# A change to a kernel

A Trainium2 kernel in raw Bass. Each change is traced through the code before it is run; then its result is given, and at the end why.

## The inputs

From the reference program:

~~~python
D_MODEL = 1024
BATCH = 1
SEQ = 256
DEPTH = 2
CTX_LEN = 256
GRID_W = 64
N_HEADS = 8
QK_NOPE = 64
QK_ROPE = 32
QK_DIM = QK_NOPE + QK_ROPE
V_DIM = 64
Q_LORA = 384
KV_LORA = 256
ROPE_BASE = 10000.0
Q_BLOCK = 128
ATTN_W = N_HEADS * V_DIM
ATTN_SCALE = QK_DIM ** -0.5
POOL_WINDOWS = (2, 4, 8, 16)
POOL_GROUPS = 4
POOL_GC = 128
POOL_W = POOL_GROUPS * POOL_GC
FFT_GROUPS = 4
FFT_GC = 128
FFT_W = FFT_GROUPS * FFT_GC
N_BRANCH = 3
OFF_Q = 0
OFF_KV = OFF_Q + Q_LORA
OFF_KR = OFF_KV + KV_LORA
OFF_POOL = OFF_KR + QK_ROPE
OFF_FFT = OFF_POOL + POOL_W
OFF_GATE = OFF_FFT + FFT_W
IN_COLS = OFF_GATE + N_BRANCH * D_MODEL
D_FF = 2816
N_EXPERTS = 8
TOP_K = 2
D_FF_EXPERT = 2816
N_DENSE = (DEPTH + 1) // 2
N_MOE = DEPTH // 2
EPS = 1e-6
kernel_name = "hybrid_mla_pool_fourier_moe_dit"
_drawn_inputs = setup_inputs
def setup_inputs(seed: int = 0) -> dict:
    key = jax.random.key(seed)
    ks = iter(jax.random.split(key, 40))
    D = D_MODEL
    def nrm(shape, scale):
        return jax.random.normal(next(ks), shape, jnp.float32) * scale
    def gain(shape):
        return 1.0 + nrm(shape, 0.02)
    return {
        'x': nrm((BATCH, SEQ, D), 1.0),
        'c': nrm((BATCH, D), 1.0),
        'ctx': nrm((BATCH, CTX_LEN, D), 1.0),
        'c_ctx': nrm((D,), 1.0),
        'w_mod': nrm((DEPTH, D, 6 * D), 0.5 * D ** -0.5),
        'b_mod': nrm((DEPTH, 6 * D), 0.02),
        'g_norm1': gain((DEPTH, D)),
        'w_in': nrm((DEPTH, D, IN_COLS), D ** -0.5),
        'b_gate': nrm((DEPTH, N_BRANCH * D), 0.02),
        'g_q': gain((DEPTH, Q_LORA)),
        'w_uq': nrm((DEPTH, Q_LORA, N_HEADS, QK_DIM), Q_LORA ** -0.5),
        'g_kv': gain((DEPTH, KV_LORA)),
        'w_ukv': nrm((DEPTH, KV_LORA, N_HEADS, QK_NOPE + V_DIM), KV_LORA ** -0.5),
        'w_pool': nrm((DEPTH, POOL_GROUPS, POOL_GC, POOL_GC), POOL_GC ** -0.5),
        's_pool': 1.0 + nrm((DEPTH, POOL_W), 0.1),
        'w_oa': nrm((DEPTH, ATTN_W, D), ATTN_W ** -0.5),
        'w_ob': nrm((DEPTH, POOL_W, D), POOL_W ** -0.5),
        'w_oc': nrm((DEPTH, FFT_W, D), FFT_W ** -0.5),
        'w_out': nrm((DEPTH, D, D), D ** -0.5),
        'g_norm2': gain((DEPTH, D)),
        'ffn_w1': nrm((N_DENSE, D, D_FF), D ** -0.5),
        'ffn_w3': nrm((N_DENSE, D, D_FF), D ** -0.5),
        'ffn_w2': nrm((N_DENSE, D_FF, D), D_FF ** -0.5),
        'moe_router': nrm((N_MOE, D, N_EXPERTS), D ** -0.5),
        'moe_bias': nrm((N_MOE, N_EXPERTS), 0.01),
        'moe_w1': nrm((N_MOE, N_EXPERTS, D, D_FF_EXPERT), D ** -0.5),
        'moe_w3': nrm((N_MOE, N_EXPERTS, D, D_FF_EXPERT), D ** -0.5),
        'moe_w2': nrm((N_MOE, N_EXPERTS, D_FF_EXPERT, D), D_FF_EXPERT ** -0.5),
        'g_final': gain((D,)),
    }
def setup_inputs(seed=0):
    import zlib
    import numpy as np
    out = dict(_drawn_inputs(seed))
    spreads = {}
    factors = {'ctx': 3.38,
     'g_norm1': 5.706,
     'b_gate': 8.0,
     'g_q': 8.0,
     'g_kv': 8.0,
     'g_norm2': 3.626,
     'moe_bias': 3.604,
     'g_final': 2.732}
    for name, (base, spread) in spreads.items():
        noise = np.random.default_rng([zlib.crc32(name.encode()), seed]).standard_normal(out[name].shape)
        drawn = base * np.exp(spread * noise) if base else spread * noise
        out[name] = __import__('jax').numpy.asarray(drawn.astype(out[name].dtype))
    for name, factor in factors.items():
        out[name] = (out[name] * factor).astype(out[name].dtype)
    return out
~~~

## The kernel

This version passes the check below. Parts that the changes do not touch are left out, as marked.

~~~python
import concourse.bass as bass
from concourse import mybir
from concourse.alu_op_type import AluOpType as ALU
ACT = mybir.ActivationFunctionType
F32 = mybir.dt.float32
F32R = mybir.dt.float32r
I32 = mybir.dt.int32
U32 = mybir.dt.uint32
AX = mybir.AxisListType.X
P = 128
D = 1024
KD = D // P
SEQ = 256
T = 2 * SEQ
DEPTH = 2
HEADS = 8
NOPE = 64
ROPE = 32
# ... lines 19 to 22 left out
KQ = Q_LORA // P
KKV = KV_LORA // P
SCALE = float(QK) ** -0.5
GROUPS = 4
PAD = 8
# ... lines 28 to 30 left out
BRANCHES = 3
FF = 2816
NF = FF // P
EXPERTS = 8
EPS = 1e-6
MODS = 6 * KD
SPLIT_BLOCKS = 16
# ... lines 38 to 44 stand in the diff
UP_FIRST = 12
DOWN = [list(range(UP_FIRST)), list(range(UP_FIRST, NF))]
USLOTS = UP_FIRST
CW = 256
CHUNKS = FF // CW
STEPS = ("ga", "gb", "w")
UNITS = len(STEPS) * CHUNKS
PAIR = 2
SLOTS = 128
MOE_UNITS = EXPERTS * UNITS + 1
# ... lines 55 to 57 left out
def split_stream():
    tiles = []
    for layer in range(DEPTH):
        tiles += [(("in", layer, j), KD) for j in range(NT)]
        tiles += [(("gate", layer, m), KD) for m in range(KD * BRANCHES)]
        tiles += [(("out", layer, j), KD) for j in range(KD)]
        if layer == 0:
            for half, ks in enumerate(DOWN):
                tiles += [((name, i), KD) for i in ks for name in ("upg", "upu")]
                tiles += [(("down", half, j), len(ks)) for j in range(KD)]
    return tiles
class Walk:
    def __init__(self):
        self.first, at, ends = {}, 0, set()
        for key, n in split_stream():
# ... lines 73 to 77 left out
        self.units = at // SPLIT_BLOCKS
# ... lines 79 to 81 left out
        self.number = {b: n + 1 for n, b in enumerate(self.marks)}
    def tile(self, *key):
        return self.number[self.first[key + ("end",)]]
    def unit(self, u):
# ... lines 86 to 99 stand in the diff
    "in_evac": NT - 1, "kr": 4, "lsq": KKV + KQ, "lss": KKV + KQ, "lvar": 2, "lstd": 2, "lrstd": 2, "lnorm": KKV + KQ,
    "fa_full": 2 * GROUPS, "fg": 2 * GROUPS, "fb_full": 2 * GROUPS, "br_c": 2 * GROUPS,
    "pads": 1, "win": sum(g + 3 for g in range(GROUPS)), "mixed": GROUPS, "pool_full": GROUPS, "br_b": GROUPS,
    "v_full": T // P, "v_sb": T // P, "qk_full": HEADS, "qk_rows": 2 * HEADS, "q_rope": 3 * HEADS,
# ... lines 104 to 110 stand in the diff
    "e_in": 16 * PASS_UNITS // STAGE, "e_hi_done": PASS_UNITS, "e_lo_done": PASS_UNITS, "e_used": PASS_UNITS,
    "et": _CHUNKS, "em": _CHUNKS, "eu": _CHUNKS + 2, "tr_full": _CHUNKS + 1, "ehT_hi": _CHUNKS + 1, "ehT_lo": _CHUNKS + 1,
# ... lines 113 to 116 left out
def load_order(walk, direct_at):
    out, seen = [], set()
    def add(item):
        if item not in seen:
            seen.add(item)
            out.append(item)
# ... lines 123 to 139 stand in the diff
            add(("d", direct_at[key]))
        for m in range(KD * BRANCHES):
            tile("gate", layer, m)
            add(("d", direct_at[("proj", layer, m // 2)]))
        for j in range(KD):
            tile("out", layer, j)
        if layer == 0:
            for half, ks in enumerate(DOWN):
# ... lines 148 to 157 stand in the diff
    walk = Walk()
    direct = direct_stream()
    direct_at = {key: n for n, key in enumerate(direct)}
    base = -(-nc.sbuf_base // 32) * 32
    end = nc.sbuf_usable_end
    class Region:
        def __init__(self, at):
            self.at = at
        def take(self, name, shape, dtype=F32):
            size = 4
            for n in shape[1:]:
                size *= n
            t = nc.alloc_sbuf_tensor_at(name, shape, dtype, offset=self.at)
            self.at = -(-(self.at + size) // 32) * 32
            assert self.at <= end, (name, self.at - end)
            return t
    fixed = Region(base)
    xT = fixed.take("xT", [P, KD, T])
    ones = fixed.take("ones", [P, P])
    ident = fixed.take("ident", [P, P])
    iota = fixed.take("iota", [P, P])
    before = fixed.take("before", [P, P])
    cond_in = fixed.take("cond_in", [P, KD, 2])
    cond_t = fixed.take("cond_t", [P, KD, 2])
    cond = fixed.take("cond", [P, KD, 2])
    mod = fixed.take("mod", [P, DEPTH, 2, MODS])
    b_mod = fixed.take("b_mod", [P, DEPTH, MODS])
    gains = fixed.take("gains", [P, 2 * DEPTH + 1, KD])
# ... lines 186 to 191 left out
    router = fixed.take("router", [P, KD, EXPERTS])
    r_bias = fixed.take("r_bias", [P, EXPERTS])
    stat = fixed.take("stat", [P, 4, 4])
    phase = fixed.at
    dense = Region(phase)
    stage = dense.take("stage", [P, 3, SPLIT_BLOCKS * P])
# ... lines 198 to 205 stand in the diff
    inv_n = dense.take("inv_n", [P, GROUPS, SEQ])
    free = dense.at
    mixer = Region(free)
# ... lines 209 to 213 left out
    early = Region(mixer.at)
# ... lines 215 to 225 left out
    gate = late.take("gate", [P, 2, T])
    gm = late.take("gm", [P, T])
    nr = Region(free)
    sq = nr.take("sq", [P, 2, T])
    var = nr.take("var", [P, T])
    std = nr.take("std", [P, T])
# ... lines 232 to 237 stand in the diff
    ff = Region(free)
    u_hi = ff.take("u_hi", [P, USLOTS, T], F32R)
# ... lines 240 to 252 left out
    y_hi = ex.take("y_hi", [P, D], F32R)
    y_lo = ex.take("y_lo", [P, D], F32R)
# ... lines 255 to 274 left out
    ps = [nc.alloc_psum_tensor(f"ps{b}", [P, 512], F32) for b in range(8)]
# ... lines 276 to 279 left out
    def S(name):
        if name not in sems:
            sems[name] = nc.alloc_semaphore(name)
# ... lines 283 to 290 stand in the diff
            return S("v_full"), earlier("v_full", layer) + T // P
        if kind == "head":
            return S("qk_full"), earlier("qk_full", layer) + 2 * (rest[0] + 1)
# ... lines 294 to 300 left out
    def items(layer):
        tiles = range(4) if layer == 0 else (2, 3)
        return [(h, q, SEQ if q < 2 else T) for h in range(HEADS) for q in tiles]
# ... lines 304 to 308 left out
    def nth(tag):
        return [t for t, _ in norms].index(tag)
    def x_done(tag):
        return {
# ... lines 313 to 336 stand in the diff
            if n >= DIRECT:
                s, v = direct_used(n - DIRECT)
                sp.wait_ge(s, v)
            sp.dma_start(dw[:, n % DIRECT, :, :], A["direct"][n]).then_inc(S(f"direct_in{n % DIRECT}"), 16)
        def load_split(u):
# ... lines 342 to 348 stand in the diff
                load_split(n)
        def experts(p):
            if p == 1:
                sp.wait_ge(S("x_add"), KD * (EXPERTS + 1))
            def load(v0, w, at):
                sp.wait_ge(S("e_lo_done"), passed("e_lo_done", p) + v0 + (w + 1))
                sp.dma_start(estage[:, w % STAGE, :], at).then_inc(S(f"e_in{w % STAGE}"), 16)
# ... lines 356 to 360 left out
            for v in range(EXPERTS * UNITS + 1, PASS_UNITS):
                sp.wait_ge(S("e_lo_done"), passed("e_lo_done", p) + (v + 1))
                sp.sem_inc(S(f"e_in{v % STAGE}"), 16)
        experts(0)
        sp.wait_ge(S("most_ready"), 1)
# ... lines 366 to 368 left out
        sp.wait_ge(S("out_ready"), KD)
        sp.dma_start(A["out"], o_fin[:, :, :]).then_inc(S("out_written"), 16)
        sp.wait_ge(S("out_written"), 16)
    @block.scalar
    def _(act):
        split_at = [0]
        def split_hi(upto):
            while split_at[0] < min(upto, walk.units):
                u = split_at[0]
                act.wait_ge(S(f"split_in{u % 3}"), 16 * (u // 3 + 1))
                if u >= DENSE_SPLIT:
                    act.wait_ge(S("walked"), walk.unit(u - DENSE_SPLIT))
# ... lines 381 to 383 left out
        def norm(tag, first):
            n = T - first
            for k in range(KD):
# ... lines 387 to 390 left out
                act.activation(sq[:, k % 2, 0:n], xT[:, k, first:T], ACT.Square).then_inc(S("norm_sq"), 1)
            act.wait_ge(S("norm_var"), 1 * nth(tag) + 1)
            act.activation(std[:, 0:n], var[:, 0:n], ACT.Sqrt).then_inc(S("norm_std"), 1)
            if tag == "fin":
                for k in range(KD):
                    act.wait_ge(S("norm_nt"), KD * nth("fin") + k + 1)
                    act.activation(o_fin[:, k, :], nt[:, k % 2, 0:n], ACT.Copy,
                                   scale=gains[:, 2 * DEPTH, k:k + 1]).then_inc(S("out_ready"), 1)
# ... lines 399 to 403 left out
            def hi(k):
                act.wait_ge(S("norm_hf"), 2 * KD * nth(tag) + len(parts) * (k + 1))
                act.activation(h_hi[:, k, first:T], hslot(k, n), ACT.Copy).then_inc(S("norm_hhi"), 1)
            act.wait_ge(S("norm_coef"), 2 * nth(tag) + 2)
# ... lines 408 to 418 left out
        act.wait_ge(S("cond_in"), 16)
        act.activation(cond_t[:, :, :], cond_in[:, :, :], ACT.Tanh, scale=0.5).then_inc(S("cond_t"), 1)
        for layer in range(DEPTH):
            lc = c0(layer)
            norm(f"n1_{layer}", 0)
            for j, name in enumerate(TILES):
# ... lines 425 to 430 left out
                if name.startswith("kv"):
                    dst = pkv[:, int(name[2]), a:T]
# ... lines 433 to 541 left out
        def experts(p):
# ... lines 543 to 573 left out
            with act.Fori(0, EXPERTS // PAIR) as e2:
# ... lines 575 to 577 left out
                for w in range(PAIR * UNITS):
                    x, c, kind = w // UNITS, w % UNITS // 3, STEPS[w % 3]
# ... lines 580 to 594 left out
            act.sem_inc(S("e_hi_done"), PASS_UNITS - EXPERTS * UNITS - SPLIT)
# ... lines 596 to 603 left out
    def _(dve):
# ... lines 605 to 612 left out
        def norm(tag, first):
            n = T - first
            dve.wait_ge(S("norm_ss"), KD * nth(tag) + KD)
            dve.tensor_scalar(var[:, 0:n], ps[6][:, 0:n], 1.0 / D, EPS, ALU.mult, ALU.add).then_inc(S("norm_var"), 1)
# ... lines 617 to 624 left out
            for k in range(KD):
# ... lines 626 to 630 left out
                dve.tensor_tensor(nt[:, k % 2, 0:n], xT[:, k, first:T], rstd[:, 0:n], ALU.mult).then_inc(S("norm_nt"), 1)
# ... lines 632 to 634 left out
                lo(KD - 2)
                lo(KD - 1)
# ... lines 637 to 659 stand in the diff
            lc = c0(layer)
            norm(f"n1_{layer}", 0)
            for j, name in enumerate(TILES):
# ... lines 663 to 668 stand in the diff
                        .then_inc(S("kr"), 1)
                    dve.wait_ge(S("kr"), earlier("kr", layer) + 2)
                    dve.tensor_tensor(kT[64:96, 0, :], kT[64:96, 0, :], kT[64:96, 1, :], ALU.add)\
# ... lines 672 to 680 left out
                if name == "fft2":
# ... lines 682 to 686 left out
                    for i in range(KKV + KQ):
                        s0 = 0 if i < KKV else lc
                        rows = pkv[:, i, :] if i < KKV else pq[:, i - KKV, s0:T]
                        gain = g_kv[:, layer, i:i + 1] if i < KKV else g_q[:, layer, i - KKV:i - KKV + 1]
                        if i in (0, KKV):
# ... lines 692 to 701 stand in the diff
                    dve.wait_ge(S("fb_full"), earlier("fb_full", layer) + n + 1)
                    if n == 0:
# ... lines 704 to 706 left out
            todo = items(layer)
# ... lines 708 to 719 left out
            def row_max(n):
                _, _, keys = todo[n]
# ... lines 722 to 726 left out
            def normalise(n):
                _, _, keys = todo[n]
# ... lines 729 to 749 left out
            for m in range(KD * BRANCHES):
# ... lines 751 to 753 left out
                dve.wait_ge(S("gate"), earlier("gate", layer) + m + 1)
# ... lines 755 to 760 left out
                else:
                    if b == 1 and j >= 1:
                        dve.wait_ge(S("y_sum"), earlier("y_sum", layer) + j)
                    dve.scalar_tensor_tensor(gm[:, 0:T - lc], gate[:, m % 2, 0:T - lc], 1.0, o, ALU.add, ALU.mult)\
                        .then_inc(S("o_used"), 1)
# ... lines 766 to 771 stand in the diff
                    .then_inc(S("y_lo"), 1)
            for j in range(KD):
                split_lo(walk.units_up_to("out", layer, j) + 1)
                dve.wait_ge(S("walked"), walk.tile("out", layer, j))
                for s in streams(layer):
                    at = s * SEQ
                    ins = dve.scalar_tensor_tensor(xT[:, j, at:at + SEQ], ps[4 + j % 2][:, at - lc:at - lc + SEQ],
# ... lines 779 to 784 stand in the diff
            norm(f"n2_{layer}", lc)
            if layer == 0:
                for half, ks in enumerate(DOWN):
                    for i in ks:
# ... lines 789 to 795 left out
                        dve.wait_ge(S("walked"), walk.tile("upu", i))
                        if i >= 2:
                            dve.wait_ge(S("u_hi"), i - 1)
                        dve.scalar_tensor_tensor(fu[:, i % 2, :], fm[:, :], 0.5, ps[2 + i % 2][:, :], ALU.mult, ALU.mult)\
                            .then_inc(S("fu"), 1)
                        split_lo(walk.units_up_to("upu", i) + 2)
# ... lines 802 to 807 stand in the diff
                        if half == 1:
                            dve.wait_ge(S("x_ffn"), j + 1)
                        for s in (0, 1):
                            at = s * SEQ
                            ins = dve.scalar_tensor_tensor(xT[:, j, at:at + SEQ], ps[4 + j % 2][:, at:at + SEQ],
# ... lines 813 to 818 stand in the diff
                coefs(1, 1)
        chain = [0]
# ... lines 821 to 825 left out
        for t in range(2):
# ... lines 827 to 833 left out
            dve.tensor_tensor(mask[:, t, :], rt_one[:, t, 0, :], rt_one[:, t, 1, :], ALU.add).then_inc(S("mask"), 1)
# ... lines 835 to 850 left out
        def experts(p):
# ... lines 852 to 857 left out
            def select(e, x, first=False):
                if not first:
                    dve.wait_ge(S("st_full"), passed("st_full", p) + e + x)
                for t in range(2):
                    at = posm[:, p, t, 0:1] if first else posm[:, p, t, bass.ds(e + x, 1)]
                    dve.tensor_scalar(sel[:, t, :], iota[:, :], at, None, ALU.is_equal).then_inc(S("sel"), 1)
# ... lines 864 to 872 left out
            def rows_lo(e, x):
                slot = w_slot[:, (x - 1) % 2:(x - 1) % 2 + 1]
                dve.wait_ge(S("w_slot"), passed("w_slot", p) + e + (x + 1))
                for f in range(2):
                    dve.wait_ge(S("y_hi_e"), passed("y_hi_e", p) + e * 2 + (2 * x + f + 1))
                    dve.scalar_tensor_tensor(y_lo[:, f * 512:f * 512 + 512], ps[3 + f][:, :], slot,
                                             y_hi[:, f * 512:f * 512 + 512], ALU.mult, ALU.subtract).then_inc(S("y_lo_e"), 1)
            def add_rows(e, x, k4):
                dve.wait_ge(S("sc_full"), passed("sc_full", p) + e * 4 + (4 * x + k4 + 5))
                for i in range(2):
                    kk = 2 * k4 + i
                    dve.scalar_tensor_tensor(xT[:, kk, SEQ:T], ps[5 + k4 % 2][:, i * SEQ:(i + 1) * SEQ],
                                             mod[:, 1, 1, 5 * KD + kk:5 * KD + kk + 1], xT[:, kk, SEQ:T],
                                             ALU.mult, ALU.add).then_inc(S("x_add"), 1)
# ... lines 887 to 896 left out
            with dve.Fori(0, EXPERTS // PAIR) as e2:
# ... lines 898 to 900 left out
                for w in range(PAIR * UNITS):
                    x, c, kind = w // UNITS, w % UNITS // 3, STEPS[w % 3]
# ... lines 903 to 926 left out
            dve.sem_inc(S("e_lo_done"), PASS_UNITS - EXPERTS * UNITS - SPLIT)
# ... lines 928 to 934 left out
        dve.sem_inc(S("experts_done"), 1)
# ... lines 936 to 944 stand in the diff
            def step(ins):
# ... lines 946 to 951 stand in the diff
                src = rows
                for a in range(g + 1):
                    reach = 1 << a
                    start = (2 << a) - 1
                    dst = win[:, a % 2, s0:2, :]
# ... lines 957 to 959 left out
                dst = win[:, (g + 1) % 2, s0:2, 0:SEQ]
                for s in range(s0, 2):
                    step(pool.tensor_tensor(win[:, (g + 1) % 2, s, 0:SEQ], win[:, g % 2, s, at:at + SEQ], inv_n[:, g, :], ALU.mult))
                if g == 0:
                    pool.wait_ge(S("lnorm"), earlier("lnorm", layer) + KKV + KQ)
# ... lines 965 to 970 stand in the diff
        def block_passes(out, key, k, rhs_hi, rhs_lo, first, last):
            b = at[0]
            assert walk.first[key] + k == b or k < 0
# ... lines 974 to 984 left out
        def direct_unit(key):
# ... lines 986 to 1005 stand in the diff
            for j, name in enumerate(TILES):
# ... lines 1007 to 1016 left out
                if name == "fft0":
                    for i in range(KKV + KQ):
                        s0 = 0 if i < KKV else lc
                        first, last = i in (0, KKV), i in (KKV - 1, KKV + KQ - 1)
# ... lines 1021 to 1030 stand in the diff
                if n == 0:
                    pe.wait_ge(S("in_evac"), earlier("in_evac", layer) + 5 + GROUPS)
# ... lines 1033 to 1054 left out
            slot = direct_unit(("pool", layer))
            for g in range(GROUPS):
                pe.wait_ge(S("mixed"), earlier("mixed", layer) + g + 1)
                if g < 2:
                    pe.wait_ge(S("br_c"), earlier("br_c", layer) + len(todo))
# ... lines 1060 to 1063 left out
            slot = direct_unit(("v", layer))
            pe.wait_ge(S("lnorm"), earlier("lnorm", layer) + KKV + KQ)
            pe.wait_ge(S("fg"), earlier("fg", layer) + len(todo))
# ... lines 1067 to 1075 left out
            def head(h):
                slot = direct_unit(("head", layer, h // 2))
                if h == 0:
                    pe.wait_ge(S("in_evac"), earlier("in_evac", layer) + NT - 1)
# ... lines 1080 to 1100 left out
            def turn(n):
                _, _, keys = todo_a[n]
# ... lines 1103 to 1110 left out
            def values(n):
                h, q, keys = todo_a[n]
                pe.wait_ge(S("pT"), earlier("pT", layer) + n + 1)
                if n % per == 0:
                    if h < 2:
                        pe.wait_ge(S("mods"), 4)
# ... lines 1117 to 1132 left out
            for m in range(KD * BRANCHES):
# ... lines 1134 to 1137 left out
                else:
                    pe.wait_ge(S("gate"), earlier("gate", layer) + m - 1)
                for k in range(KD):
                    block_passes(ps[m % 2][:, 0:T - lc], ("gate", layer, m), k, h_hi[:, k, lc:T], h_lo[:, k, lc:T], k == 0, k == KD - 1)
                slot = direct_unit(("proj", layer, m // 2))
# ... lines 1143 to 1145 left out
                else:
                    pe.wait_ge(S("o_used"), earlier("o_used", layer) + m - 1)
# ... lines 1148 to 1153 stand in the diff
                else:
                    pe.wait_ge(S("x_mix"), earlier("x_mix", layer) + j - 1)
                for k in range(KD):
# ... lines 1157 to 1162 stand in the diff
                    for i in ks:
                        if i < 2:
                            pe.wait_ge(S("o_used"), KD * BRANCHES)
                        else:
                            pe.wait_ge(S("fu"), i - 1)
                        for w, key in enumerate(("upg", "upu")):
                            for k in range(KD):
# ... lines 1170 to 1177 stand in the diff
                        else:
                            pe.wait_ge(S("x_ffn"), KD * half + j - 1)
                        if j == 0:
# ... lines 1181 to 1187 stand in the diff
                ins = pe.matmul(ps[7][:, t * 8:t * 8 + 8], hslot(k, SEQ)[:, t * P:(t + 1) * P], router[:, k, :], start=(k == 0), stop=(k == KD - 1))
        ins.then_inc(S("lg_full"), 1)
        pe.wait_ge(S("norm_hlo"), KD * nth("n2_1") + KD)
        for n in range(8):
# ... lines 1192 to 1194 left out
            else:
                pe.wait_ge(S("gate"), earlier("gate", 1) + KD * BRANCHES)
# ... lines 1197 to 1205 left out
        pe.matmul(ps[7][:, 48:56], ones[:, :], mask[:, 1, :], start=False, stop=True).then_inc(S("cnt_full"), 1)
        pe.wait_ge(S("htok"), 8)
        pe.wait_ge(S("most_ready"), 1)
        def experts(p):
# ... lines 1210 to 1212 left out
            else:
                pe.sem_inc(S("sc_full"), 4)
# ... lines 1215 to 1256 left out
            def down(c_, pc, c, v0, w):
                hi, lo = split_unit(v0, w)
                pe.wait_ge(S("ehT_lo"), passed("ehT_lo", p) + c_ + (pc + 2))
                for i in range(2):
                    a_hi, a_lo = ehT_hi[:, pc % 2, i, :], ehT_lo[:, pc % 2, i, :]
                    first, last = c == 0 and i == 0, c == CHUNKS - 1 and i == 1
# ... lines 1263 to 1324 left out
def _blocks(w):
    k, c = w.shape[0] // P, w.shape[1] // P
    return w.reshape(k, P, c, P).transpose(0, 2, 1, 3)
def _constants():
    import numpy as np
    t = np.arange(SEQ)
    half = ROPE // 2
# ... lines 1332 to 1335 left out
    rope = np.zeros((P, T), np.float32)
# ... lines 1337 to 1343 left out
    dft_c = np.concatenate([np.cos(a), np.sin(a)], axis=1) / np.sqrt(P)
    b = 2 * np.pi * np.outer(t, t) / SEQ
    dft_l = np.stack([np.cos(b), -np.sin(b)], axis=1) / np.sqrt(SEQ)
    dft_l = dft_l.reshape(2, P, 2, SEQ).transpose(1, 0, 2, 3)
    inv_n = np.zeros((P, GROUPS, SEQ), np.float32)
# ... lines 1349 to 1352 left out
    out = {
        "ones": np.ones((P, P)), "ident": np.eye(P), "iota": np.tile(np.arange(P), (P, 1)),
# ... lines 1355 to 1357 left out
def layout(i):
# ... lines 1359 to 1374 left out
        at = {"kv": off_kv, "q": 0, "fft": off_fft, "pool": off_pool}[name[:-1]] + g * P
        return w[:, at:at + P]
    split = []
    for key, _ in split_stream():
        kind = key[0]
# ... lines 1380 to 1387 left out
        elif kind in ("upg", "upu"):
# ... lines 1389 to 1394 left out
    split = np.concatenate(split, axis=0)
    split = split.reshape(-1, SPLIT_BLOCKS, P, P).transpose(0, 2, 1, 3).reshape(-1, P, SPLIT_BLOCKS * P)
    direct = []
# ... lines 1398 to 1406 stand in the diff
            unit[:] = v.transpose(1, 0, 2).reshape(P, DIRECT_BLOCKS, P)
        elif kind == "head":
# ... lines 1409 to 1415 left out
        else:
            for x in range(2):
                j, b = divmod(2 * key[2] + x, BRANCHES)
# ... lines 1419 to 1424 stand in the diff
    down = i["moe_w2"][0].reshape(EXPERTS, CHUNKS, 2, P, D).transpose(0, 1, 3, 2, 4).reshape(EXPERTS * CHUNKS, P, 2 * D)
    moe = np.zeros((MOE_UNITS, P, 2 * D), np.float32)
    moe[0:-1:3] = up[:, :, 0].reshape(EXPERTS * CHUNKS, P, 2 * D)
# ... lines 1428 to 1430 left out
    gains = np.concatenate([np.stack([i["g_norm1"], i["g_norm2"]], axis=1).reshape(2 * DEPTH, D), i["g_final"][None]], axis=0)
    x = np.concatenate([i["ctx"][0], i["x"][0]], axis=0)
    out = {
        "x": cols(x).transpose(0, 2, 1), "cond": cols(np.stack([i["c_ctx"], i["c"][0]], axis=0)).transpose(0, 2, 1),
        "b_mod": cols(i["b_mod"]), "gains": cols(gains), "b_gate": cols(i["b_gate"]), "s_pool": cols(i["s_pool"]),
# ... lines 1436 to 1442 stand in the diff
    import concourse.bacc as bacc
    import numpy as np
# ... lines 1445 to 1453 left out
~~~

## The check

Each version is built for the chip and then run in the instruction-level simulator with its race detector on. The run must end, and the outputs must be finite and agree with the reference within bounds. A version can fail by a data race, a semaphore race, a deadlock, NaN or inf, wrong values, a read of memory that it has not written, or a refusal by the build. The simulator fills memory that was never written with NaN and refuses most reads of bytes that still belong to an earlier tile.

## Change 1, to the kernel above

~~~diff
--- before.py
+++ after.py
@@ -38,7 +38,7 @@
 DIRECT_BLOCKS = 8
 STAGE = 6
 SPLIT = 3
-DIRECT = 4
+DIRECT = 2
 DENSE_SPLIT = 2
 TILES = ["kv0", "kv1", "kr", "q0", "q1", "q2"] + [f"fft{g}" for g in range(GROUPS)] + [f"pool{g}" for g in range(GROUPS)]
 NT = len(TILES)
@@ -86,14 +86,42 @@
         return self.number[SPLIT_BLOCKS * (u + 1) - 1]
     def units_up_to(self, *key):
         return self.first[key + ("end",)] // SPLIT_BLOCKS + 1
+EARLY_MODS = 2 * KD
+GC = 512
+GT = GC // P
+GROUP_UNITS = KD // 2
+MOD_GROUPS = [(0, g) for g in range(EARLY_MODS // GT, MODS // GT)] + [(1, g) for g in range(MODS // GT)]
+def mod_streams(layer, g):
+    return (1,) if layer == 1 and g >= 2 * KD // GT else (0, 1)
+def mod_plan():
+    plan = {("in", 0, j): 1 for j in range(12)}
+    plan |= {("gate", 0, m): 1 for m in range(2, 22)}
+    plan |= {("out", 0, j): 1 for j in range(KD)}
+    plan |= {("upu", i): 2 for i in range(UP_FIRST)}
+    plan |= {("down", 0, j): 1 for j in range(KD)}
+    plan |= {("upu", i): 1 for i in range(UP_FIRST, UP_FIRST + 8)}
+    return plan
+MOD_FLUSH = [("in", 0, NT - 1), ("gate", 0, KD * BRANCHES - 1), ("upu", NF - 1)]
+def sum_plan():
+    tiles = [key for key, _ in split_stream()]
+    plan, done, at = {}, 0, 0
+    for key in tiles:
+        at += mod_plan().get(key, 0)
+        upto = (at if key in MOD_FLUSH else at - 3) // GROUP_UNITS
+        if upto > done:
+            plan[key] = list(range(done, upto))
+            done = upto
+    assert done == len(MOD_GROUPS)
+    return plan
+def flushed(n):
+    tiles = [key for key, _ in split_stream()]
+    return sum(len(v) for key, v in sum_plan().items() if tiles.index(key) <= tiles.index(MOD_FLUSH[n]))
 def direct_stream():
-    out = [("mod", 0, j) for j in range(MODS)]
+    out = []
     for layer in range(DEPTH):
         out += [("pool", layer), ("v", layer)]
         out += [("head", layer, n) for n in range(HEADS // 2)]
         out += [("proj", layer, n) for n in range(KD * BRANCHES // 2)]
-        if layer == 0:
-            out += [("mod", 1, j) for j in range(MODS)]
     return out
 _ITEMS = HEADS * T // P
 FIRST_LAYER = {
@@ -104,7 +132,7 @@
     "s_full": _ITEMS, "max": _ITEMS, "neg_max": _ITEMS, "prob": _ITEMS, "rden": _ITEMS, "pn": _ITEMS,
     "t_full": _ITEMS, "pT": _ITEMS, "pv": _ITEMS, "br_a": HEADS,
     "gate": KD * BRANCHES, "o_full": KD * BRANCHES, "o_used": KD * BRANCHES, "y_part": KD, "y_sum": KD,
-    "y_hi": KD, "y_lo": KD, "x_mix": KD, "mods": 4,
+    "y_hi": KD, "y_lo": KD, "x_mix": KD, "mods": 6,
 }
 _CHUNKS, _GATHERS = EXPERTS * CHUNKS, EXPERTS + 1
 FIRST_PASS = {
@@ -123,17 +151,9 @@
     def tile(*key):
         for u in range(walk.first[key] // SPLIT_BLOCKS, walk.first[key + ("end",)] // SPLIT_BLOCKS + 1):
             add(("s", u))
-    def mods(layer, first, last):
-        for j in range(first, last):
-            add(("d", direct_at[("mod", layer, j)]))
-    mods(0, 0, 2 * KD)
     for layer in range(DEPTH):
         for j in range(NT):
             tile("in", layer, j)
-            if layer == 0:
-                mods(0, 2 * KD + 2 * j, 2 * KD + 2 * j + 2)
-        if layer == 0:
-            mods(0, 2 * KD + 2 * NT, MODS)
         for m in range(2 * DENSE_SPLIT):
             tile("gate", layer, m)
         for key in [("pool", layer), ("v", layer)] + [("head", layer, n) for n in range(HEADS // 2)]:
@@ -148,10 +168,8 @@
                 for i in ks:
                     tile("upg", i)
                     tile("upu", i)
-                    mods(1, 2 * i, 2 * i + 2)
                 for j in range(KD):
                     tile("down", half, j)
-            mods(1, 2 * NF, MODS)
     assert len(out) == walk.units + len(direct_at)
     return out
 def build(nc, A):
@@ -198,8 +216,11 @@
     whi = dense.take("whi", [P, DENSE_SPLIT, SPLIT_BLOCKS, P], F32R)
     wlo = dense.take("wlo", [P, DENSE_SPLIT, SPLIT_BLOCKS, P], F32R)
     dw = dense.take("dw", [P, DIRECT, DIRECT_BLOCKS, P])
+    mw_a = Region(dense.at).take("mw_a", [P, EARLY_MODS // 2, KD, P])
     h_hi = dense.take("h_hi", [P, KD, T], F32R)
     h_lo = dense.take("h_lo", [P, KD, T], F32R)
+    gw = dense.take("gw", [P, 2, 2, GC])
+    acc = dense.take("acc", [P, 2, 2, GC])
     rope = dense.take("rope", [P, T])
     dft_c = dense.take("dft_c", [P, 2 * P])
     dft_l = dense.take("dft_l", [P, 2, 2, SEQ])
@@ -232,6 +253,7 @@
     rstd = nr.take("rstd", [P, T])
     nt = nr.take("nt", [P, 2, T])
     hf = nr.take("hf", [P, KD, SEQ])
+    mw_b = Region(nr.at).take("mw_b", [P, EARLY_MODS // 2, KD, P])
     lr = Region(free)
     lsq = lr.take("lsq", [P, 2, T])
     lstd = lr.take("lstd", [P, 2, T])
@@ -283,8 +305,6 @@
         return sems[name]
     def direct_used(n):
         kind, layer, *rest = direct[n]
-        if kind == "mod":
-            return S("mod_tile"), MODS * layer + rest[0] + 1
         if kind == "pool":
             return S("pool_full"), earlier("pool_full", layer) + GROUPS
         if kind == "v":
@@ -313,24 +333,35 @@
             "n1_0": (S("x_in"), 16), "n2_0": (S("x_mix"), KD), "n1_1": (S("x_ffn"), 2 * KD),
             "n2_1": (S("x_mix"), 2 * KD), "fin": None,
         }[tag]
-    CONSTS = 17
+    EARLY_CONSTS = 7
+    TABLES = 9
+    FLUSH_TILES = [EARLY_MODS, EARLY_MODS + GT * flushed(0), MODS]
     ctx_block = nc.Block()
     block = ctx_block.__enter__()
     @block.sync
     def _(sp):
         small = [
-            (cond_in, A["cond"]), (ones, A["ones"]), (b_mod, A["b_mod"]), (gains, A["gains"]),
+            (ones, A["ones"]), (b_mod, A["b_mod"]), (gains, A["gains"]),
             (b_gate, A["b_gate"]), (s_pool, A["s_pool"]), (g_q, A["g_q"]), (g_kv, A["g_kv"]),
-            (router, A["router"]), (r_bias, A["r_bias"]), (ident, A["ident"]), (iota, A["iota"]),
-            (before, A["before"]), (rope, A["rope"]), (dft_c, A["dft_c"]), (dft_l, A["dft_l"]),
-            (inv_n, A["inv_n"]),
         ]
-        assert len(small) == CONSTS
+        tables = [
+            (rope, A["rope"]), (dft_c, A["dft_c"]), (dft_l, A["dft_l"]), (inv_n, A["inv_n"]), (ident, A["ident"]),
+            (router, A["router"]), (r_bias, A["r_bias"]), (iota, A["iota"]), (before, A["before"]),
+        ]
+        assert len(small) == EARLY_CONSTS and len(tables) == TABLES
         def load_small(t, a):
             full = tuple(slice(None) for _ in t.shape)
             return sp.dma_start(t[full], a)
-        load_small(*small[0]).then_inc(S("cond_in"), 16)
+        load_small(cond_in, A["cond"]).then_inc(S("cond_in"), 16)
+        load_small(*small[0]).then_inc(S("consts"), 16)
+        def load_early_mods(q):
+            for j in range(4 * q, 4 * q + 4):
+                dst = (mw_a, mw_b)[j // (EARLY_MODS // 2)][:, j % (EARLY_MODS // 2), :, :]
+                sp.dma_start(dst, A["early"][j]).then_inc(S(f"early_in{q}"), 16)
+        load_early_mods(0)
         sp.dma_start(xT[:, :, :], A["x"]).then_inc(S("x_in"), 16)
+        for q in range(1, EARLY_MODS // 4):
+            load_early_mods(q)
         for t, a in small[1:]:
             load_small(t, a).then_inc(S("consts"), 16)
         def load_direct(n):
@@ -342,7 +373,10 @@
             if u >= 3:
                 sp.wait_ge(S("lo_done"), u - 2)
             sp.dma_start(stage[:, u % 3, :], A["split"][u]).then_inc(S(f"split_in{u % 3}"), 16)
-        for kind, n in load_order(walk, direct_at):
+        for at, (kind, n) in enumerate(load_order(walk, direct_at)):
+            if at == 3:
+                for t, a in tables:
+                    load_small(t, a).then_inc(S("tables"), 16)
             if kind == "d":
                 load_direct(n)
             else:
@@ -637,23 +671,47 @@
         def coefs(layer, i):
             for s in (0, 1):
                 at = (3 * i + 1) * KD
+                if (layer, i, s) == (1, 1, 0):
+                    dve.sem_inc(S("norm_coef"), 1)
+                    continue
                 dve.scalar_tensor_tensor(coef[:, 2 * layer + i, s, :], mod[:, layer, s, at:at + KD], 1.0,
                                          gains[:, 2 * layer + i, :], ALU.add, ALU.mult)\
                     .then_inc(S("norm_coef"), 1)
         def mods(layer, first, last):
-            dve.wait_ge(S("mod_tile"), MODS * layer + last)
             rows = ps[7][:, 0:2 * MODS].rearrange("p (j s) -> p j s", s=2)
             for s in (0, 1):
-                dve.tensor_tensor(mod[:, layer, s, first:last], rows[:, first:last, s], b_mod[:, layer, first:last],
+                upto = min(last, 2 * KD) if layer == 1 and s == 0 else last
+                dve.tensor_tensor(mod[:, layer, s, first:upto], rows[:, first:upto, s], b_mod[:, layer, first:upto],
                                   ALU.add).then_inc(S("mods"), 1)
+        group_unit = [0]
+        def mod_units(*key):
+            for _ in range(mod_plan().get(key, 0)):
+                u = group_unit[0]
+                n, quarter = divmod(u, GROUP_UNITS)
+                dve.wait_ge(S(f"group_in{u % 2}"), 16 * (u // 2 + 1))
+                if quarter == 0 and n >= 2:
+                    dve.wait_ge(S("mod_sum"), n - 1)
+                for half in range(2):
+                    k = 2 * quarter + half
+                    if k > 0:
+                        dve.wait_ge(S("acc_step"), KD * n + k)
+                    for s in mod_streams(*MOD_GROUPS[n]):
+                        dst, w, c = acc[:, n % 2, s, :], gw[:, u % 2, half, :], cond_t[:, k, s:s + 1]
+                        if k == 0:
+                            ins = dve.tensor_scalar(dst, w, c, None, ALU.mult)
+                        else:
+                            ins = dve.scalar_tensor_tensor(dst, w, c, dst, ALU.mult, ALU.add)
+                    ins.then_inc(S("acc_step"), 1)
+                group_unit[0] += 1
         dve.wait_ge(S("cond_t"), 1)
         dve.scalar_tensor_tensor(cond[:, :, :], cond_t[:, :, :], 1.0, cond_in[:, :, :], ALU.add, ALU.mult)\
             .then_inc(S("cond"), 1)
         dve.wait_ge(S("cond"), 1)
         dve.tensor_scalar(cond_t[:, :, :], cond[:, :, :], 0.5, None, ALU.mult).then_inc(S("cond"), 1)
-        dve.wait_ge(S("consts"), 16 * (CONSTS - 1))
+        dve.wait_ge(S("consts"), 16 * EARLY_CONSTS)
         dve.tensor_scalar(half_b[:, :, :], b_gate[:, :, :], 0.5, None, ALU.mult).then_inc(S("half_b"), 1)
-        mods(0, 0, 2 * KD)
+        dve.wait_ge(S("mod_tile"), EARLY_MODS)
+        mods(0, 0, EARLY_MODS)
         dve.wait_ge(S("mods"), 2)
         coefs(0, 0)
         for layer in range(DEPTH):
@@ -663,6 +721,7 @@
                 split_lo(walk.units_up_to("in", layer, j) + 1)
                 if name == "kr":
                     dve.wait_ge(S("walked"), walk.tile("in", layer, j))
+                    dve.wait_ge(S("tables"), 16 * TABLES)
                     dve.tensor_tensor(kT[64:96, 0, :], ps[j % 2][64:96, :], rope[64:96, :], ALU.mult)\
                         .then_inc(S("kr"), 1)
                     dve.tensor_tensor(kT[64:96, 1, :], ps[j % 2][96:128, :], rope[96:128, :], ALU.mult)\
@@ -692,10 +751,10 @@
                             dve.wait_ge(S("lrstd"), earlier("lrstd", layer) + (1 if i == 0 else 2))
                         dve.scalar_tensor_tensor(rows, rows, gain, lstd[:, 0 if i < KKV else 1, s0:T], ALU.mult, ALU.mult)\
                             .then_inc(S("lnorm"), 1)
+                mod_units("in", layer, j)
             if layer == 0:
-                mods(0, 2 * KD, MODS)
-                dve.wait_ge(S("mods"), 4)
-                coefs(0, 1)
+                dve.wait_ge(S("mod_sum"), flushed(0))
+                mods(0, FLUSH_TILES[0], FLUSH_TILES[1])
             n = 0
             for s in streams(layer):
                 for g in range(GROUPS):
@@ -766,6 +825,12 @@
                     dve.wait_ge(S("o_used"), earlier("o_used", layer) + m + 1)
                     dve.tensor_tensor(yacc[:, j, lc:T], yacc[:, j, lc:T], gm[:, 0:T - lc], ALU.add)\
                         .then_inc(S("y_part" if b == 1 else "y_sum"), 1)
+                mod_units("gate", layer, m)
+            if layer == 0:
+                dve.wait_ge(S("mod_sum"), flushed(1))
+                mods(0, FLUSH_TILES[1], FLUSH_TILES[2])
+                dve.wait_ge(S("mods"), 6)
+                coefs(0, 1)
             for j in range(KD):
                 dve.wait_ge(S("y_hi"), earlier("y_hi", layer) + j + 1)
                 dve.scalar_tensor_tensor(h_lo[:, j, lc:T], yacc[:, j, lc:T], 0.5, h_hi[:, j, lc:T], ALU.mult, ALU.subtract)\
@@ -779,6 +844,7 @@
                                                    mod[:, layer, s, 2 * KD + j:2 * KD + j + 1],
                                                    xT[:, j, at:at + SEQ], ALU.mult, ALU.add)
                 ins.then_inc(S("x_mix"), 1)
+                mod_units("out", layer, j)
                 if layer == DEPTH - 1 and j == KD - 1:
                     dve.wait_ge(S("lo_done"), walk.units)
                     dve.sem_inc(S("e_lo_done"), STAGE)
@@ -802,6 +868,7 @@
                         dve.wait_ge(S("u_hi"), i + 1)
                         dve.tensor_tensor(u_lo[:, i % USLOTS, :], fu[:, i % 2, :], u_hi[:, i % USLOTS, :], ALU.subtract)\
                             .then_inc(S("u_lo"), 1)
+                        mod_units("upu", i)
                     for j in range(KD):
                         split_lo(walk.units_up_to("down", half, j) + 1)
                         dve.wait_ge(S("walked"), walk.tile("down", half, j))
@@ -813,6 +880,8 @@
                                                            mod[:, 0, s, 5 * KD + j:5 * KD + j + 1],
                                                            xT[:, j, at:at + SEQ], ALU.mult, ALU.add)
                         ins.then_inc(S("x_ffn"), 1)
+                        mod_units("down", half, j)
+                dve.wait_ge(S("mod_sum"), flushed(2))
                 mods(1, 0, MODS)
                 dve.wait_ge(S("mods"), earlier("mods", 1) + 2)
                 coefs(1, 0)
@@ -936,9 +1005,17 @@
         norm("fin", SEQ)
     @block.gpsimd
     def _(pool):
+        def load_groups(first, last):
+            for u in range(first, last):
+                if u >= 2:
+                    pool.wait_ge(S("acc_step"), 2 * (u - 1))
+                pool.dma_start(gw[:, u % 2, :, :], A["groups"][u]).then_inc(S(f"group_in{u % 2}"), 16)
+        before_windows = GROUP_UNITS * flushed(0)
         for layer in range(DEPTH):
             s0 = streams(layer)[0]
             lc = c0(layer)
+            if layer == 0:
+                load_groups(0, before_windows)
             pool.wait_ge(S("norm_hlo"), KD * nth(f"n1_{layer}") + KD)
             pool.memset(pool_in[:, :, :, :], 0.0).then_inc(S("pads"), 1)
             n = [0]
@@ -946,6 +1023,7 @@
                 n[0] += 1
                 ins.then_inc(S("win"), 1)
                 pool.wait_ge(S("win"), earlier("win", layer) + n[0])
+            pool.wait_ge(S("tables"), 16 * TABLES)
             for g in range(GROUPS):
                 pool.wait_ge(S("in_evac"), earlier("in_evac", layer) + 5 + GROUPS + g + 1)
                 rows = pool_in[:, g, s0:2, :]
@@ -965,6 +1043,8 @@
                 pool.tensor_tensor(mixed[:, 0, g, lc:T].rearrange("p (s t) -> p s t", t=SEQ), dst, rows[:, :, PAD:PAD + SEQ], ALU.subtract)\
                     .then_inc(S("mixed"), 1)
                 pool.wait_ge(S("mixed"), earlier("mixed", layer) + g + 1)
+            if layer == 0:
+                load_groups(before_windows, GROUP_UNITS * len(MOD_GROUPS))
     @block.tensor
     def _(pe):
         at = [0]
@@ -986,20 +1066,32 @@
             n = direct_at[key]
             pe.wait_ge(S(f"direct_in{n % DIRECT}"), 16 * (n // DIRECT + 1))
             return n % DIRECT
-        def mod_tiles(layer, first, last):
-            for j in range(first, last):
-                slot = direct_unit(("mod", layer, j))
+        def early_mods():
+            for j in range(EARLY_MODS):
+                if j % 4 == 0:
+                    pe.wait_ge(S(f"early_in{j // 4}"), 16 * 4)
+                w = (mw_a, mw_b)[j // (EARLY_MODS // 2)]
                 for k in range(KD):
-                    ins = pe.matmul(ps[7][:, 2 * j:2 * j + 2], dw[:, slot, k, :], cond_t[:, k, :], start=(k == 0), stop=(k == KD - 1))
+                    ins = pe.matmul(ps[7][:, 2 * j:2 * j + 2], w[:, j % (EARLY_MODS // 2), k, :], cond_t[:, k, :], start=(k == 0), stop=(k == KD - 1))
                 ins.then_inc(S("mod_tile"), 1)
+        def mod_sums(*key):
+            for n in sum_plan().get(key, []):
+                layer, g = MOD_GROUPS[n]
+                pe.wait_ge(S("acc_step"), KD * (n + 1))
+                pe.wait_ge(S("mods"), 2 if n < flushed(0) else 4 if n < flushed(1) else 6)
+                for t in range(GT):
+                    for s in mod_streams(layer, g):
+                        at = 2 * (GT * g + t) + s
+                        ins = pe.matmul(ps[7][:, at:at + 1], acc[:, n % 2, s, t * P:(t + 1) * P], ones[:, 0:1], start=True, stop=True)
+                ins.then_inc(S("mod_sum"), 1)
         def norm(tag, first):
             for k in range(KD):
                 pe.wait_ge(S("norm_sq"), KD * nth(tag) + k + 1)
                 pe.matmul(ps[6][:, 0:T - first], ones[:, :], sq[:, k % 2, 0:T - first], start=(k == 0), stop=(k == KD - 1))\
                     .then_inc(S("norm_ss"), 1)
         pe.wait_ge(S("cond"), 2)
-        mod_tiles(0, 0, 2 * KD)
-        pe.wait_ge(S("consts"), 16 * (CONSTS - 1))
+        early_mods()
+        pe.wait_ge(S("consts"), 16 * EARLY_CONSTS)
         for layer in range(DEPTH):
             lc = c0(layer)
             norm(f"n1_{layer}", 0)
@@ -1021,10 +1113,9 @@
                         pe.wait_ge(S("lsq"), earlier("lsq", layer) + i + 1)
                         pe.matmul(ps[6 if i < KKV else 2][:, s0:T], ones[:, :], lsq[:, i % 2, s0:T], start=first, stop=last)\
                             .then_inc(S("lss"), 1)
-                if layer == 0:
-                    mod_tiles(0, 2 * KD + 2 * j, 2 * KD + 2 * j + 2)
+                mod_sums("in", layer, j)
             if layer == 0:
-                mod_tiles(0, 2 * KD + 2 * NT, MODS)
+                pe.wait_ge(S("tables"), 16 * TABLES)
             todo = [(s, g) for s in streams(layer) for g in range(GROUPS)]
             def channels(n):
                 s, g = todo[n]
@@ -1148,6 +1239,7 @@
                 for k in range(KB):
                     ins = pe.matmul(ps[2 + m % 2][:, 0:T - lc], dw[:, slot, 4 * (m % 2) + k, :], br[:, b, k, lc:T], start=(k == 0), stop=(k == KB - 1))
                 ins.then_inc(S("o_full"), 1)
+                mod_sums("gate", layer, m)
             for j in range(KD):
                 if j < 2:
                     pe.wait_ge(S("pT"), earlier("pT", layer) + len(todo_a))
@@ -1157,6 +1249,7 @@
                     if j == 0:
                         pe.wait_ge(S("y_lo"), earlier("y_lo", layer) + k + 1)
                     block_passes(ps[4 + j % 2][:, 0:T - lc], ("out", layer, j), k, h_hi[:, k, lc:T], h_lo[:, k, lc:T], k == 0, k == KD - 1)
+                mod_sums("out", layer, j)
             norm(f"n2_{layer}", lc)
             if layer == 0:
                 for half, ks in enumerate(DOWN):
@@ -1170,8 +1263,7 @@
                                 if i == 0 and w == 0:
                                     pe.wait_ge(S("norm_hlo"), KD * nth("n2_0") + k + 1)
                                 block_passes(ps[2 * w + i % 2][:, :], (key, i), k, h_hi[:, k, :], h_lo[:, k, :], k == 0, k == KD - 1)
-                        if 2 * i < MODS:
-                            mod_tiles(1, 2 * i, 2 * i + 2)
+                        mod_sums("upu", i)
                     for j in range(KD):
                         if half == 0 and j < 2:
                             pe.wait_ge(S("x_mix"), KD)
@@ -1181,7 +1273,7 @@
                             pe.wait_ge(S("u_lo"), ks[-1] + 1)
                         for n, i in enumerate(ks):
                             block_passes(ps[4 + j % 2][:, :], ("down", half, j), n, u_hi[:, i % USLOTS, :], u_lo[:, i % USLOTS, :], n == 0, n == len(ks) - 1)
-                mod_tiles(1, 2 * NF, MODS)
+                        mod_sums("down", half, j)
         pe.wait_ge(S("norm_hhi"), KD * nth("n2_1") + KD)
         for t in range(2):
             for k in range(KD):
@@ -1398,9 +1490,7 @@
     for key in direct_stream():
         kind, layer = key[0], key[1]
         unit = np.zeros((P, DIRECT_BLOCKS, P), np.float32)
-        if kind == "mod":
-            unit[:] = _blocks(i["w_mod"][layer][:, key[2] * P:(key[2] + 1) * P])[:, 0].transpose(1, 0, 2)
-        elif kind == "pool":
+        if kind == "pool":
             unit[:, 0:GROUPS] = i["w_pool"][layer].transpose(1, 0, 2)
         elif kind == "v":
             v = i["w_ukv"][layer][:, :, NOPE:].reshape(KKV, P, HEADS * VD)
@@ -1419,6 +1509,12 @@
                 w = i[("w_oa", "w_ob", "w_oc")[b]][layer]
                 unit[:, 4 * x:4 * x + 4] = _blocks(w[:, j * P:(j + 1) * P])[:, 0].transpose(1, 0, 2)
         direct.append(unit)
+    early = np.stack([_blocks(i["w_mod"][0][:, j * P:(j + 1) * P])[:, 0].transpose(1, 0, 2) for j in range(EARLY_MODS)])
+    groups = []
+    for layer, g in MOD_GROUPS:
+        w = i["w_mod"][layer][:, g * GC:(g + 1) * GC].reshape(GROUP_UNITS, 2, P, GC)
+        groups.append(w.transpose(0, 2, 1, 3))
+    groups = np.concatenate(groups)
     up = np.stack([i["moe_w1"][0], i["moe_w3"][0]], axis=0)
     up = up.reshape(2, EXPERTS, 2, 4, P, CHUNKS, CW).transpose(1, 5, 2, 4, 3, 0, 6)
     up = up.reshape(EXPERTS, CHUNKS, 2, P, 4 * 2 * CW)
@@ -1436,7 +1532,7 @@
         "g_q": cols(i["g_q"]), "g_kv": cols(i["g_kv"]),
         "router": i["moe_router"][0].reshape(KD, P, EXPERTS).transpose(1, 0, 2),
         "r_bias": np.broadcast_to(i["moe_bias"][0], (P, EXPERTS)),
-        "split": split, "direct": np.stack(direct), "moe": moe,
+        "split": split, "direct": np.stack(direct), "early": early, "groups": groups, "moe": moe,
     }
     return {k: np.ascontiguousarray(v) for k, v in out.items()} | _constants()
 def kernel(**inputs):
~~~

### Trace

1. Hunks in order.
- `DIRECT` 4→2. New helpers split modulation columns into 16 early tiles and 20 groups of 512. `direct_stream` loses its mod units; `"mods"` becomes 6.
- `load_order` drops mods.
- New tiles: `mw_a` (over `h_hi`/`h_lo`), `gw`, `acc`, `mw_b` (after `hf`).
- SP: 7 `consts`, 9 `tables`, `early_in{q}`.
- DVE: `coefs` replaces one instruction by `sem_inc`; `mods` is partial; `mod_units` builds `acc`; three flushes.
- Pool: `load_groups`.
- PE: `early_mods`, `mod_sums` in `ps[7]`.
- Host: `early`, `groups`.

2. Space. `dw` shrinks 16→8 KiB; `gw` and `acc` add 2·2·512·4 = 8 KiB each, so dense grows 8 KiB. `nr` is 22 KiB, plus `mw_b` at 32 KiB. Mixer sizes are left out, so the total cannot be formed.

3. Does `mw_a` hit live bytes? It is 8·8·128·4 = 32 KiB, exactly `h_hi` (16) plus `h_lo` (16). ACT writes `h_hi` only after `norm_coef`, which follows `dve.wait_ge(S("mod_tile"), EARLY_MODS)`. `gw` lies beyond. `mw_b` starts past `hf`, so the early `sq` writes miss it; the printed Pool memset waits for `norm_hlo`. Ordered.

4. Constants. `consts` counts 1+6 = 7 and `tables` 9. DVE waits for tables at `kr`, PE after the in loop, Pool before its windows. SP issues the tables at item 3, before any `lo_done` wait, so they cannot block.

5. `DIRECT = 2`. Units per layer: pool 0, v 1, heads 2–5, proj 6–17. `proj1` (7) now waits for unit 5, all heads, and gate split unit 9 sits behind it in SP order. Could something need unit 9 before the heads end? `act.wait_ge(S("walked"), walk.unit(u - DENSE_SPLIT))` makes hi(9) wait for unit 7, gate tiles 0 and 1, which PE walks after attention. Later, proj k waits for output m = 2k−3, and the next gate unit's conversion already needs a later walk. No cycle.

6. Plan sums: 12+20+8+24+8+8 = 80 = 20·4. By `("in",0,13)` 12//4 = 3 groups; by gate 23, 32//4 = 8; by `("upu",21)` 20. `FLUSH_TILES` = [16, 28, 48], matching eight layer-0 groups over tiles 16–47.

7. Group pipeline. Unit 2 waits `acc_step` ≥ 2, so unit 0's reads of slot 0 are over. Unit 8 (n=2, in tile 8) waits `mod_sum` ≥ 1, issued by PE at in tile 6 (7−3 = 4). Unit 32 (out 0) waits 7, issued at gate 20 (31−3 = 28). Unit 44 (upu 2) waits 10, issued at upu 1 (44−3 = 41). Unit 76 (upu 16) waits 18, issued at upu 14 (75−3 = 72). PE waits only on units from earlier tiles, or from tiles 11, 21 and 19 at the flushes. Pool's `load_groups(0, 12)` ends once `acc_step` ≥ 20, at in tile 9, before pool tile 10 could need `pads`. No deadlock appears.

8. Values. Group rows 256·quarter + 128·half + p pair with `cond_t[:, k]`, k = 2·quarter+half; the ones matmul sums partitions into column 2·tile+s. Layer 1 stream 0 is computed for tiles 0–15 only; `coefs(1, 0)` uses 8–15, and the later stages printed for layer 1 use stream 1. The skipped coefficient is unused since `n2_1` starts at `lc`.

9. `ps[7]`. Each sum is a single `start=True, stop=True` matmul, so the bank-wide bit clear loses nothing. PE waits `mods` 2, 4 or 6, so DVE's flush read is over before new writes. Attention takes the bank after `mods` ≥ 4. Group sums resume at gate tiles past m=2, by which time the projections have consumed all three branches; their exact waits are left out.

10. The added `dve.sem_inc(S("norm_coef"), 1)`. Neighbours on DVE: `mods(1, 0, MODS)`, a wait for `mods` ≥ 8, `coefs(1, 0)`, then `coefs(1, 1)`. Does anything wait between the two `coefs`? None is printed. `norm_coef` stands at 4 before them. `coefs(1, 0)` gives two increments on completion (s=0, s=1); the `sem_inc` gives a third, with no engine instruction carrying it.

11. Who waits? ACT: `act.wait_ge(S("norm_coef"), 2 * nth(tag) + 2)`. With `n1_1` third in the norm order, that is 6, meant for both `coefs(1, 0)` writes. The Trainium skill's PSUM page states that sequencer-only semaphore instructions wait only for earlier instructions to be dispatched, not completed, so such an increment is not a completion signal. Hence 4 + (s=0) + (`sem_inc`) = 6 is reachable while the s=1 write of `coef[:, 2, 1, :]` is in flight; even 5 is reachable before either write. Before the change all four increments rode on DVE instructions.

12. Does another line protect it? The kernel's own `dve.sem_inc(S("e_lo_done"), STAGE)` is preceded by `dve.wait_ge(S("lo_done"), walk.units)`, a wait on DVE's own completions; the new one has no such wait on `norm_coef`. ACT's other waits around `norm_coef` are left out (408–418); DVE's `norm_nt` follows the coefficients in order and may hide the stale read in time. It would not change which increments can meet the wait at 6.

13. Weighing. Tile aliasing, plan counts, slot reuse and bank phases hold in the printed lines; space is unproven. The one fault found is the bare increment, able to stand in for a coefficient write at the `n1_1` wait. The ambiguity exists on every schedule for a checker that treats `sem_inc` as unordered with pending DVE work, though a milder model would let it through. The forecast is a semaphore race on `norm_coef`.

Verdict before the run: it fails with a semaphore race (chance of passing: 42 in 100).

### Result

The version passed the check.

## Why change 1 passed

A near version was refused by the build:

~~~text
ValueError: I-7062: Engine Pool is invalid for TensorScalarPtr instruction. Must be DVE. A scalar_tensor_tensor runs only on the Vector engine (DVE), and the compiler refuses the program. Use nc.vector.scalar_tensor_tensor
  line 1558, in kernel: build(nc, aps)
  line 997, in build: @block.gpsimd
  line 1028, in _: mod_units(("in", layer, j))
  line 1017, in mod_units: ins = pool.scalar_tensor_tensor(dst, gw[:, u % 2, half, :], cond_t[:, k, s:s + 1], dst, ALU.mult, ALU.add)
~~~

From that version to this one (the hunks that bear on the fault; 11 others are left out):

~~~diff
--- before.py
+++ after.py
@@ -700,4 +684,24 @@
                 dve.tensor_tensor(mod[:, layer, s, first:upto], rows[:, first:upto, s], b_mod[:, layer, first:upto],
                                   ALU.add).then_inc(S("mods"), 1)
+        group_unit = [0]
+        def mod_units(*key):
+            for _ in range(mod_plan().get(key, 0)):
+                u = group_unit[0]
+                n, quarter = divmod(u, GROUP_UNITS)
+                dve.wait_ge(S(f"group_in{u % 2}"), 16 * (u // 2 + 1))
+                if quarter == 0 and n >= 2:
+                    dve.wait_ge(S("mod_sum"), n - 1)
+                for half in range(2):
+                    k = 2 * quarter + half
+                    if k > 0:
+                        dve.wait_ge(S("acc_step"), KD * n + k)
+                    for s in mod_streams(*MOD_GROUPS[n]):
+                        dst, w, c = acc[:, n % 2, s, :], gw[:, u % 2, half, :], cond_t[:, k, s:s + 1]
+                        if k == 0:
+                            ins = dve.tensor_scalar(dst, w, c, None, ALU.mult)
+                        else:
+                            ins = dve.scalar_tensor_tensor(dst, w, c, dst, ALU.mult, ALU.add)
+                    ins.then_inc(S("acc_step"), 1)
+                group_unit[0] += 1
         dve.wait_ge(S("cond_t"), 1)
         dve.scalar_tensor_tensor(cond[:, :, :], cond_t[:, :, :], 1.0, cond_in[:, :, :], ALU.add, ALU.mult)\
@@ -997,34 +1006,15 @@
     @block.gpsimd
     def _(pool):
-        unit, acc_step = [0], [0]
-        def mod_units(key):
-            for _ in range(mod_plan().get(key, 0)):
-                u = unit[0]
-                n, quarter = divmod(u, GROUP_UNITS)
-                pool.wait_ge(S(f"group_in{u % 2}"), 16 * (u // 2 + 1))
-                if quarter == 0 and n >= 2:
-                    pool.wait_ge(S("mod_sum"), n - 1)
-                todo = mod_streams(*MOD_GROUPS[n])
-                for half in range(2):
-                    k = 2 * quarter + half
-                    if acc_step[0]:
-                        pool.wait_ge(S("acc_step"), acc_step[0])
-                    for s in todo:
-                        dst = acc[:, n % 2, s, :]
-                        if k == 0:
-                            ins = pool.tensor_scalar(dst, gw[:, u % 2, half, :], cond_t[:, k, s:s + 1], None, ALU.mult)
-                        else:
-                            ins = pool.scalar_tensor_tensor(dst, gw[:, u % 2, half, :], cond_t[:, k, s:s + 1], dst, ALU.mult, ALU.add)
-                    ins.then_inc(S("acc_step"), 1)
-                    acc_step[0] += 1
-                pool.wait_ge(S("acc_step"), acc_step[0])
-                pool.sem_inc(S("group_used"), 1)
-                unit[0] += 1
-        pool.wait_ge(S("cond"), 2)
+        def load_groups(first, last):
+            for u in range(first, last):
+                if u >= 2:
+                    pool.wait_ge(S("acc_step"), 2 * (u - 1))
+                pool.dma_start(gw[:, u % 2, :, :], A["groups"][u]).then_inc(S(f"group_in{u % 2}"), 16)
+        before_windows = GROUP_UNITS * flushed(0)
         for layer in range(DEPTH):
             s0 = streams(layer)[0]
             lc = c0(layer)
-            for j in range(NT):
-                mod_units(("in", layer, j))
+            if layer == 0:
+                load_groups(0, before_windows)
             pool.wait_ge(S("norm_hlo"), KD * nth(f"n1_{layer}") + KD)
             pool.memset(pool_in[:, :, :, :], 0.0).then_inc(S("pads"), 1)
~~~

The near version broke on the engine that accumulates the modulation sums. There `pool.scalar_tensor_tensor(dst, gw[:, u % 2, half, :], ...)` was issued on Pool, and the build refused it: "Engine Pool is invalid for TensorScalarPtr instruction. Must be DVE." That rule comes from the message. Here the line is `ins = dve.scalar_tensor_tensor(dst, w, c, dst, ALU.mult, ALU.add)`, and of this work Pool has only the loads, in `load_groups`.

The move needed its ordering redone. Each in-place step waits `dve.wait_ge(S("acc_step"), KD * n + k)`, because the Trainium skill's VectorE page says back-to-back DVE ops do not make a read-after-write safe. `pool.wait_ge(S("acc_step"), 2 * (u - 1))` protects each `gw` slot: before unit u loads, units up to u−2 have given 2(u−1) increments. PE reads after `KD * (n + 1)`, and DVE reuses an `acc` slot after `mod_sum` ≥ n−1.

The bare `dve.sem_inc(S("norm_coef"), 1)` does not expose the coefficients. ACT first passes `act.wait_ge(S("norm_var"), 1 * nth(tag) + 1)`, and `norm_var` is raised by a DVE instruction queued after `coefs`, on an engine the skill calls strict FIFO. The pass alone does not settle chip timing.

The trace in hindsight. Step 10 holds as written; steps 12 and 13 went wrong. Step 11 counts correctly that `norm_coef` can reach 6 through the bare increment, if it is allowed to pass earlier DVE work. Step 12 then asks for another protecting line and names only `norm_nt`, which "may hide the stale read in time". It passed over the printed `act.wait_ge(S("norm_var"), 1 * nth(tag) + 1)`, which precedes the `norm_coef` wait in ACT's `norm`. Its increment rides on the `var` `tensor_scalar`, issued on DVE after both `coefs` calls, so the coefficient writes lie ahead of it in a FIFO queue.

Step 13 called the increment a fault on that omission, and rested its forecast on it; the passing run reported nothing. The bare increment stays in the passing version, but no unsafe read follows from the printed lines.

No step asked whether `scalar_tensor_tensor` suits its engine, the near version's fault. The unit and flush counts of steps 6 and 7 recount correctly.

To carry over. When a bare `sem_inc` replaces an increment on an engine instruction, check whether an earlier wait in the consumer is met only by the increment on a later engine instruction of the producing engine (not by another bare `sem_inc`) before calling it a race. When an accumulation changes engine, check that the engine accepts the instruction and that its in-place steps and buffer reuse are waited for.
